# Tile context construction in the host wrapper: the whole kernel body is traced with linearized scheduling

A Trainium2 kernel in Tile, reviewed for correctness before it was run.

## The reference

~~~python
import math
import jax, jax.numpy as jnp
from jax import lax
import numpy as np
D_MODEL = 1024
BATCH = 1
SEQ = 512
DEPTH = 1
D_MIX = D_MODEL
D_HYENA = D_MIX // 2
D_ATTN = D_MIX - D_HYENA
HEAD_DIM = 64
N_HEADS = D_ATTN // HEAD_DIM
HYENA_ORDER = 2
SHORT_CONV = 3
FILTER_EMB = 33
FILTER_BANDS = (FILTER_EMB - 1) // 2
FILTER_WIDTH = 64
N_DIRS = 2
DECAY_TARGET = 1e-2
FAST_DECAY_PCT = 0.3
SLOW_DECAY_PCT = 1.5
DILATED_PATTERNS = ((128, 1), (512, 4), (2048, 16))
D_FF = 2816
RMS_EPS = 1e-6
NEG_INF = -1e30
kernel_name = "hybrid_hyena_dilated_attn_macaron_block"
def rmsnorm(x, g):
    xf = x.astype(jnp.float32)
    y = xf * lax.rsqrt(jnp.mean(xf * xf, axis=-1, keepdims=True) + RMS_EPS)
    return (y * g.astype(jnp.float32)).astype(x.dtype)
def swiglu(h, w_gate, w_up, w_down):
    return (jax.nn.silu(h @ w_gate) * (h @ w_up)) @ w_down
def alibi_slopes():
    return jnp.asarray(np.array([2.0 ** (-8.0 * (i + 1) / N_HEADS) for i in range(N_HEADS)], np.float32))
def short_conv(u, w, b):
    L = u.shape[1]
    r = SHORT_CONV // 2
    up = jnp.pad(u, ((0, 0), (r, r), (0, 0)))
    y = b
    for i in range(SHORT_CONV):
        y = y + up[:, i:i + L] * w[i]
    return y
def hyena_filters(L, fw1, fb1, fw2, fb2, fw3, fb3, fw_out, f_freq):
    t = jnp.linspace(0.0, 1.0, L, dtype=jnp.float32)[:, None]
    w = 2.0 * math.pi * jnp.arange(L, dtype=jnp.float32)[:, None] / L
    f = jnp.linspace(1e-4, FILTER_BANDS - 1, FILTER_BANDS, dtype=jnp.float32)[None, :]
    z = jnp.concatenate([t, jnp.cos(f * w), -jnp.sin(f * w)], axis=-1)
    freq = f_freq.astype(jnp.float32)
    h = jnp.sin(freq * (z @ fw1.astype(jnp.float32) + fb1.astype(jnp.float32)))
    h = jnp.sin(freq * (h @ fw2.astype(jnp.float32) + fb2.astype(jnp.float32)))
    h = jnp.sin(freq * (h @ fw3.astype(jnp.float32) + fb3.astype(jnp.float32)))
    k = (h @ fw_out.astype(jnp.float32)).reshape(L, HYENA_ORDER, N_DIRS, D_HYENA)
    max_decay = math.log(DECAY_TARGET) / FAST_DECAY_PCT
    min_decay = math.log(DECAY_TARGET) / SLOW_DECAY_PCT
    deltas = jnp.linspace(min_decay, max_decay, D_HYENA, dtype=jnp.float32)
    decay = jnp.exp(-t * jnp.abs(deltas)[None, :])
    return k * decay[:, None, None, :]
def bidir_long_conv(u, h_fwd, h_bwd, skip):
    L = u.shape[1]
    h_full = jnp.concatenate([h_fwd, jnp.zeros_like(h_fwd[:1]), h_bwd[:0:-1]], axis=0)
    Hf = jnp.fft.rfft(h_full, axis=0)
    U = jnp.fft.rfft(u, n=2 * L, axis=1)
    y = jnp.fft.irfft(U * Hf[None], n=2 * L, axis=1)[:, :L]
    return y + u * skip
def hyena_mixer(u3, conv_w, conv_b, fw1, fb1, fw2, fb2, fw3, fb3, fw_out, f_freq, f_skip):
    L = u3.shape[1]
    u = short_conv(u3.astype(jnp.float32), conv_w.astype(jnp.float32), conv_b.astype(jnp.float32))
    v, x1, x2 = jnp.split(u, 3, axis=-1)
    filt = hyena_filters(L, fw1, fb1, fw2, fb2, fw3, fb3, fw_out, f_freq)
    skip = f_skip.astype(jnp.float32)
    z = v
    for o, gate in enumerate((x1, x2)):
        z = gate * bidir_long_conv(z, filt[:, o, 0], filt[:, o, 1], skip[o])
    return z
def dilated_window_attention(q, k, v, window, dilation, slopes):
    B, S, H, Dh = q.shape
    R = window // (2 * dilation)
    Lsub = S // dilation
    nblk = -(-Lsub // R)
    Lp = nblk * R
    def to_sub(a):
        return a.reshape(B, Lsub, dilation, H, Dh).transpose(0, 2, 3, 1, 4)
    qs, ks, vs = to_sub(q), to_sub(k), to_sub(v)
    qs = jnp.pad(qs, ((0, 0), (0, 0), (0, 0), (0, Lp - Lsub), (0, 0)))
    pad_kv = ((0, 0), (0, 0), (0, 0), (R, Lp - Lsub + R), (0, 0))
    ks, vs = jnp.pad(ks, pad_kv), jnp.pad(vs, pad_kv)
    qb = qs.reshape(B, dilation, H, nblk, R, Dh)
    def band(a):
        ab = a.reshape(B, dilation, H, nblk + 2, R, Dh)
        return jnp.concatenate([ab[:, :, :, :nblk], ab[:, :, :, 1:nblk + 1], ab[:, :, :, 2:]], axis=4)
    kb, vb = band(ks), band(vs)
    scores = jnp.einsum('bdhnqc,bdhnkc->bdhnqk', qb, kb) / math.sqrt(Dh)
    qi = jnp.arange(nblk)[:, None, None] * R + jnp.arange(R)[None, :, None]
    kj = jnp.arange(nblk)[:, None, None] * R + jnp.arange(3 * R)[None, None, :] - R
    rel = kj - qi
    valid = (jnp.abs(rel) <= R) & (kj >= 0) & (kj < Lsub)
    alibi = -slopes[:, None, None, None] * (dilation * jnp.abs(rel)).astype(jnp.float32)[None]
    scores = jnp.where(valid, scores + alibi[None, None], NEG_INF)
    m = jnp.max(scores, axis=-1, keepdims=True)
    p = jnp.exp(scores - m)
    den = jnp.sum(p, axis=-1, keepdims=True)
    out = jnp.einsum('bdhnqk,bdhnkc->bdhnqc', p, vb) / den
    lse = (m + jnp.log(den))[..., 0]
    out = out.reshape(B, dilation, H, Lp, Dh)[:, :, :, :Lsub].transpose(0, 3, 1, 2, 4).reshape(B, S, H, Dh)
    lse = lse.reshape(B, dilation, H, Lp)[..., :Lsub].transpose(0, 3, 1, 2).reshape(B, S, H)
    return out, lse
def dilated_attention_mixer(a3):
    B, S, _ = a3.shape
    a3 = a3.astype(jnp.float32)
    q, k, v = [t.reshape(B, S, N_HEADS, HEAD_DIM) for t in jnp.split(a3, 3, axis=-1)]
    slopes = alibi_slopes()
    outs, lses = [], []
    for window, dilation in DILATED_PATTERNS:
        o, l = dilated_window_attention(q, k, v, window, dilation, slopes)
        outs.append(o)
        lses.append(l)
    wts = jax.nn.softmax(jnp.stack(lses, axis=0), axis=0)
    out = jnp.sum(wts[..., None] * jnp.stack(outs, axis=0), axis=0)
    return out.reshape(B, S, D_ATTN)
def setup_inputs(seed: int = 0) -> dict:
    key = jax.random.key(seed)
    ks = jax.random.split(key, 32)
    f32 = jnp.float32
    nrm = lambda k, shape, s: jax.random.normal(k, shape, f32) * s
    gain = lambda k, n: 1.0 + 0.02 * jax.random.normal(k, (n,), f32)
    D, F = D_MODEL, D_FF
    return {
        "x": jax.random.normal(ks[0], (BATCH, SEQ, D), f32),
        "ffn1_norm_g": gain(ks[1], D),
        "ffn1_w_gate": nrm(ks[2], (D, F), D ** -0.5),
        "ffn1_w_up": nrm(ks[3], (D, F), D ** -0.5),
        "ffn1_w_down": nrm(ks[4], (F, D), F ** -0.5),
        "mix_norm_g": gain(ks[5], D),
        "w_in": nrm(ks[6], (D, 3 * D_HYENA + 3 * D_ATTN), D ** -0.5),
        "hy_conv_w": nrm(ks[7], (SHORT_CONV, 3 * D_HYENA), SHORT_CONV ** -0.5),
        "hy_conv_b": nrm(ks[8], (3 * D_HYENA,), 0.02),
        "hy_filt_w1": nrm(ks[9], (FILTER_EMB, FILTER_WIDTH), FILTER_EMB ** -0.5),
        "hy_filt_b1": nrm(ks[10], (FILTER_WIDTH,), 0.1),
        "hy_filt_w2": nrm(ks[11], (FILTER_WIDTH, FILTER_WIDTH), FILTER_WIDTH ** -0.5),
        "hy_filt_b2": nrm(ks[12], (FILTER_WIDTH,), 0.1),
        "hy_filt_w3": nrm(ks[13], (FILTER_WIDTH, FILTER_WIDTH), FILTER_WIDTH ** -0.5),
        "hy_filt_b3": nrm(ks[14], (FILTER_WIDTH,), 0.1),
        "hy_filt_w_out": nrm(ks[15], (FILTER_WIDTH, HYENA_ORDER * N_DIRS * D_HYENA), 0.1 * FILTER_WIDTH ** -0.5),
        "hy_filt_freq": 1.0 + 0.1 * jax.random.normal(ks[16], (FILTER_WIDTH,), f32),
        "hy_filt_skip": nrm(ks[17], (HYENA_ORDER, D_HYENA), 0.5),
        "hy_out_norm_g": gain(ks[18], D_HYENA),
        "attn_out_norm_g": gain(ks[19], D_ATTN),
        "w_out": nrm(ks[20], (D_MIX, D), D_MIX ** -0.5),
        "ffn2_norm_g": gain(ks[21], D),
        "ffn2_w_gate": nrm(ks[22], (D, F), D ** -0.5),
        "ffn2_w_up": nrm(ks[23], (D, F), D ** -0.5),
        "ffn2_w_down": nrm(ks[24], (F, D), F ** -0.5),
        "final_norm_g": gain(ks[25], D),
    }
def reference(x, ffn1_norm_g, ffn1_w_gate, ffn1_w_up, ffn1_w_down, mix_norm_g, w_in,
              hy_conv_w, hy_conv_b, hy_filt_w1, hy_filt_b1, hy_filt_w2, hy_filt_b2,
              hy_filt_w3, hy_filt_b3, hy_filt_w_out, hy_filt_freq, hy_filt_skip,
              hy_out_norm_g, attn_out_norm_g, w_out, ffn2_norm_g, ffn2_w_gate, ffn2_w_up,
              ffn2_w_down, final_norm_g):
    for _ in range(DEPTH):
        x = x + 0.5 * swiglu(rmsnorm(x, ffn1_norm_g), ffn1_w_gate, ffn1_w_up, ffn1_w_down)
        h = rmsnorm(x, mix_norm_g)
        proj = h @ w_in
        y_hy = hyena_mixer(proj[..., :3 * D_HYENA], hy_conv_w, hy_conv_b,
                           hy_filt_w1, hy_filt_b1, hy_filt_w2, hy_filt_b2,
                           hy_filt_w3, hy_filt_b3, hy_filt_w_out, hy_filt_freq, hy_filt_skip)
        y_at = dilated_attention_mixer(proj[..., 3 * D_HYENA:])
        y = jnp.concatenate([rmsnorm(y_hy, hy_out_norm_g), rmsnorm(y_at, attn_out_norm_g)], axis=-1)
        x = x + (y.astype(x.dtype) @ w_out)
        x = x + 0.5 * swiglu(rmsnorm(x, ffn2_norm_g), ffn2_w_gate, ffn2_w_up, ffn2_w_down)
    return rmsnorm(x, final_norm_g)
_drawn_inputs = setup_inputs
def setup_inputs(seed=0):
    import zlib
    import numpy as np
    out = dict(_drawn_inputs(seed))
    spreads = {}
    factors = {'ffn1_norm_g': 4.625,
     'hy_out_norm_g': 6.678,
     'attn_out_norm_g': 5.939,
     'ffn2_norm_g': 8.0,
     'final_norm_g': 2.796}
    for name, (base, spread) in spreads.items():
        noise = np.random.default_rng([zlib.crc32(name.encode()), seed]).standard_normal(out[name].shape)
        drawn = base * np.exp(spread * noise) if base else spread * noise
        out[name] = __import__('jax').numpy.asarray(drawn.astype(out[name].dtype))
    for name, factor in factors.items():
        out[name] = (out[name] * factor).astype(out[name].dtype)
    return out
~~~

## The kernel before

This version passed the check below.

Parts that the change does not touch are left out, as marked.

~~~python
import math
from contextlib import ExitStack
import numpy as np
import concourse.bass as bass
import concourse.tile as tile
from concourse import mybir
from concourse.masks import make_identity
from concourse._compat import with_exitstack
F32 = mybir.dt.float32
F32R = mybir.dt.float32r
AF = mybir.ActivationFunctionType
ALU = mybir.AluOpType
PSUM = bass.MemoryType.PSUM
DRAM = bass.MemoryType.DRAM
P = 128
S = 512
D = 1024
DT = D // P
FF = 2816
FT = FF // P
HALF = FT // 2
C = 512
CT = C // P
HD = 64
NH = 8
EPS = 1e-6
BIG = 1e30
PAIRS = ((0, 2), (1, 3))
EMB = 33
FW = 64
CW = 256
NG1, NGM, NGH, NGA, NG2, NGF, NCW, NCB = 0, 8, 16, 20, 24, 32, 40, 76
NCOL = 88
WR, WB, HQ, SB, UC, ZB, X1B, UR = 2, 3, 3, 3, 3, 3, 3, 3
TWO_PI = 2.0 * math.pi
SLOW, AFR, NWARM = 1.05, 0.5, 12
LM, LH, LA, L2 = 4, 2, 1, 6
PQ, HB, HS = -0.5, -0.5, 0.3
# ... lines 39 to 50 left out
class Merge:
# ... lines 52 to 81 left out
    def run(self, until=None):
        while self.live and (until is None or until.t is None):
            best, moved = None, False
            for s in list(self.live):
                req = s[4]
                while req is not None and req[0] == "W" and req[1].t is not None:
                    s[3] = self.now = max(s[3], req[1].t)
                    self._step(s)
                    req, moved = s[4], True
                if req is None or req[0] == "W":
                    continue
# ... lines 93 to 120 left out
class Weights:
# ... lines 122 to 124 left out
    def load(self, i):
        if i < len(self.srcs) and i not in self.raw:
            self.raw[i] = self.g.wp.tile([P, 1024], F32, tag="wr", name="wr", bufs=WR)
            self.g.nc.sync.dma_start(self.raw[i], self.srcs[i])
    def start(self):
        k = 0 if 0 in self.raw else 1
        if k == 1:
            self.raw[0] = self.g.wp.tile([P, 1024], F32, tag="wr", name="wr", bufs=WR)
            self.hi[0] = self.g.wp.tile([P, 1024], F32R, tag="wh", name="wh", bufs=WB)
            self.lo[0] = self.g.wp.tile([P, 1024], F32R, tag="wl", name="wl", bufs=WB)
# ... lines 135 to 139 left out
    def high(self, i):
        if i < len(self.srcs) and i not in self.hi:
            self.load(i)
            self.hi[i] = self.g.wp.tile([P, 1024], F32R, tag="wh", name="wh", bufs=WB)
            self.g.nc.scalar.activation(self.hi[i], self.raw[i], AF.Copy)
    def low(self, i):
        if i < len(self.srcs) and i not in self.lo:
            self.high(i)
            self.lo[i] = self.g.wp.tile([P, 1024], F32R, tag="wl", name="wl", bufs=WB)
            self.g.nc.vector.tensor_tensor(out=self.lo[i], in0=self.raw[i],
                                           in1=self.hi[i].bitcast(F32), op=ALU.subtract)
    def early(self, pool, i, tiles):
        (h0, h1), (l0, l1) = self.hi[i], self.lo[i] = tuple(tiles[:2]), tuple(tiles[2:])
        self.raw[i] = None
        for k, (h, l) in enumerate(((h0, l0), (h1, l1))):
            w = pool.tile([P, S], F32, tag="sr", name="sr", bufs=2)
# ... lines 156 to 172 left out
def gained(g, src, col, pool=None):
    nc = g.nc
    if pool is None:
        hi = g.wp.tile([P, S], F32R, tag="xh", name="xh", bufs=DT)
        lo = g.wp.tile([P, S], F32R, tag="xl", name="xl", bufs=DT)
    else:
        hi, lo = (pool.tile([P, S], F32R, tag="X", name="yg", bufs=8) for _ in range(2))
# ... lines 180 to 184 left out
class SumSq:
    def __init__(self, g):
        self.g, self.acc, self.last = g, None, None
    def add(self, src, last=False):
        g = self.g
        if self.acc is None:
            self.acc = g.wp.tile([P, S], F32, tag="ssq", name="ssq", bufs=2)
            g.nc.scalar.activation(self.acc, src, AF.Square)
            return
        sq = g.wp.tile([P, S], F32, tag="sq", name="sq", bufs=2)
# ... lines 195 to 201 left out
    def rstd(self, n, lag, res, m, ev):
# ... lines 203 to 210 left out
        std = g.wp.tile([P, S], F32, tag="sq", name="std", bufs=2)
# ... lines 212 to 214 left out
        res["rb"] = g.wp.tile([P, S], F32, tag="rb", name="rb", bufs=1)
        nc.vector.reciprocal(res["rb"], std)
        m.fire(ev)
    def rstd_cols(self, n, lag, res, m, ev):
# ... lines 219 to 228 left out
        std = g.wp.tile([P, 4], F32, tag="std", name="std", bufs=2)
        nc.scalar.activation(std, pc[:, 0:4], AF.Sqrt, bias=g.eps, scale=1.0 / n)
        rc = g.wp.tile([P, 4], F32, tag="rc", name="rc", bufs=2)
# ... lines 232 to 239 left out
        res["rb"] = g.wp.tile([P, S], F32, tag="rb", name="rb", bufs=1)
# ... lines 241 to 243 left out
def spread(g, ps, col, n):
    g.nc.tensor.matmul(ps, col.to_broadcast([P, n]), g.ident, start=True, stop=True)
def psum(g, name):
    return g.ps.tile([P, S], F32, tag="ps", name=name)
def ffn(g, m, fp, xg, nrm, nev, done, tail=None):
    nc = g.nc
    evs = {}
    def evac(ft, pg, pu, ev):
# ... lines 252 to 254 left out
        z = fp.tile([P, S], F32, tag="z", name="z", bufs=2)
        u = fp.tile([P, S], F32, tag="u", name="u", bufs=2)
# ... lines 257 to 261 left out
        hi = fp.tile([P, S], F32R, tag="gh", name="gh", bufs=HALF)
        lo = fp.tile([P, S], F32R, tag="gl", name="gl", bufs=HALF)
# ... lines 264 to 325 left out
def split_tab(g, pool, name, src):
    nc = g.nc
    raw = g.wp.tile([P, 1024], F32, tag="wr", name="tabraw", bufs=WR)
    nc.sync.dma_start(raw, src)
    hi = pool.tile([P, 1024], F32R, tag=name + "h", name=name + "h", bufs=1)
    lo = pool.tile([P, 1024], F32R, tag=name + "l", name=name + "l", bufs=1)
# ... lines 332 to 334 left out
def sin_layer(g, pool, out, ps, n, b, fr):
    nc = g.nc
    a = pool.tile([P, S], F32, tag="ff", name="fa", bufs=1)
    t = pool.tile([P, S], F32, tag="dec", name="ft", bufs=1)
# ... lines 339 to 352 left out
def filters(g, m, pool, tpool, a, start, done):
# ... lines 354 to 358 left out
    fq = pool.tile([P, 4], F32, tag="fq", name="fq", bufs=1)
    nc.sync.dma_start(fq, a["fcol"])
    zt = pool.tile([P, S], F32, tag="fr", name="zt", bufs=1)
    nc.sync.dma_start(zt[:EMB], a["zpos"])
    w1 = pool.tile([P, FW], F32, tag="w1", name="w1", bufs=1)
    nc.sync.dma_start(w1[:EMB], a["fw1"])
    w2 = pool.tile([P, 3 * FW], F32, tag="w2", name="w2", bufs=1)
    nc.sync.dma_start(w2[:FW], a["fw23"])
    yield on_p(0.9, ps=1)
    ps = psum(g, "pf")
    nc.tensor.matmul(ps[:FW], w1[:EMB], zt[:EMB], start=True, stop=True)
    yield on_v(4.0, 6.0)
    h1 = pool.tile([P, S], F32, tag="fr", name="h1", bufs=1)
# ... lines 372 to 374 left out
    ps = psum(g, "pf")
    nc.tensor.matmul(ps[:FW], w2[:FW, 0:FW], h1[:FW], start=True, stop=True)
    yield on_v(4.0, 6.0)
    h2 = pool.tile([P, S], F32, tag="fr", name="h2", bufs=1)
# ... lines 379 to 381 left out
    ps = psum(g, "pf")
    nc.tensor.matmul(ps, w2[:FW, FW:3 * FW], h2[:FW], start=True, stop=True)
    yield on_v(4.0, 6.0)
    h3 = pool.tile([P, S], F32, tag="fr", name="h3", bufs=1)
# ... lines 386 to 388 left out
    hs = pool.tile([P, S], F32R, tag="hd", name="hd", bufs=1)
    hl = pool.tile([P, S], F32R, tag="fh", name="hl", bufs=1)
# ... lines 391 to 393 left out
    for o in range(2):
        wab = [pool.tile([P, C], F32, tag=t, name="fw", bufs=1) for t in ("fr", "ff")]
# ... lines 396 to 400 left out
        for op in (ALU.add, ALU.subtract):
            yield on_v(1.2, 1.0)
            w = pool.tile([P, C], F32, tag="dec", name="w", bufs=1)
            nc.vector.tensor_tensor(out=w, in0=wab[0], in1=wab[1], op=op)
            wh = pool.tile([P, C], F32R, tag="fwh", name="fwh", bufs=2)
            wl = pool.tile([P, C], F32R, tag="fwl", name="fwl", bufs=2)
            split_to(g, wh, wl, w)
            ws.append((wh, wl))
        sk = pool.tile([P, C], F32, tag="fr", name="sk", bufs=1)
        nc.sync.dma_start(sk[0:1], a["skip"][:, o * C:(o + 1) * C])
        acc = {}
        for r in range(4):
            dec = pool.tile([P, C], F32, tag="dec", name="dec", bufs=1)
            nc.sync.dma_start(dec, a["decay"][r])
            for i in (1, 0):
                yield on_p(0.43, ps=1)
                ps = psum(g, "pf")
                b = slice(r * P, (r + 1) * P)
                nc.tensor.matmul(ps, hs[:, b], ws[i][0], start=True, stop=False)
                nc.tensor.matmul(ps, hs[:, b], ws[i][1], start=False, stop=True)
                yield on_v(1.2, 1.2)
                f = pool.tile([P, C], F32, tag="ff", name="ff", bufs=1)
                nc.vector.tensor_tensor(out=f, in0=ps, in1=dec, op=ALU.mult)
                m.free(ps=1)
                if r == 0 and i == 1:
                    t0 = pool.tile([P, C], F32, tag="hn", name="t0", bufs=1)
# ... lines 427 to 432 left out
                fh = pool.tile([P, C], F32R, tag="fh", name="fh", bufs=1)
                fl = pool.tile([P, C], F32R, tag="fl", name="fl", bufs=1)
                nc.scalar.activation(fh, f, AF.Copy)
                nc.vector.tensor_tensor(out=fl, in0=f, in1=fh.bitcast(F32), op=ALU.subtract)
                for ii in ((i,) if r % 2 == 0 else (i, 1 - i)):
                    yield on_p(0.65, ps=1)
                    ps = psum(g, "pf")
                    t = slice((2 * r + ii) * P, (2 * r + ii + 1) * P)
                    mm3(nc, ps, (g.ftab[0][:, t], g.ftab[1][:, t]), (fh, fl), True, True)
                    yield on_v(0.6)
                    m.free(ps=1)
                    hp = lambda n: pool.tile([P, C], F32, tag="H", name="H" + n, bufs=8)
# ... lines 445 to 458 left out
        for i, row, slot, op, u, v in (
# ... lines 460 to 468 left out
            ho = pool.tile([P, C], F32, tag=("ff", "dec")[i], name="ho", bufs=1)
            nc.vector.tensor_tensor(out=ho, in0=acc[u], in1=acc[v], op=op)
            put(row, slot, ho)
            if row in (1, 2):
                hn = pool.tile([P, C], F32, tag="hn", name="hn", bufs=1)
# ... lines 474 to 497 left out
def spectrum(g, pool, z, hsrc, half, m, free, freed, zfree):
    nc, v = g.nc, g.nc.vector
    tt = lambda o, a, b, op: v.tensor_tensor(out=o, in0=a, in1=b, op=op)
    ADD, SUB, MUL = ALU.add, ALU.subtract, ALU.mult
    xt = lambda n: pool.tile([P, 2 * CW], F32, tag="X", name="X" + n, bufs=8)
    lo_, hi_ = slice(0, CW), slice(CW, 2 * CW)
    def fwd(r):
# ... lines 505 to 507 left out
        for i in range(2):
            t = slice((2 * r + i) * P, (2 * r + i + 1) * P)
            mm3(nc, ps[:, i * CW:(i + 1) * CW], (g.ftab[0][:, t], g.ftab[1][:, t]),
                (zz[0][:, b], zz[1][:, b]), True, True)
        return ps
    def hload(row):
        h = pool.tile([P, 2 * CW], F32, tag="hq", name="hq", bufs=HQ)
# ... lines 515 to 573 left out
    def parts(a, b):
        yield on_v(1.2, S=2)
        out = []
        for op in (ADD, SUB):
            s = xt("so")
            tt(v3(s), v3(a), b, op)
            sh = pool.tile([P, 2 * CW], F32R, tag="Sh", name="Sh", bufs=SB)
# ... lines 581 to 584 left out
        for s, sh in out:
            sl = pool.tile([P, 2 * CW], F32R, tag="Sl", name="Sl", bufs=SB)
# ... lines 587 to 606 left out
class Mixer:
# ... lines 608 to 638 left out
    def evac(self, ft, ps):
        g, nc = self.g, self.g.nc
        yield wait(self.nev)
        if ft < 12:
            yield on_v(0.6, 0.2, ur=1)
            u = self.hp.tile([P, 6 * P], F32, tag="ur", name="ur", bufs=UR)
# ... lines 645 to 647 left out
            out = (self.hp.tile([P, S], F32, tag="uc", name="uc", bufs=UC) if ft < 8 else
                   self.mid.tile([P, S], F32, tag="yh", name="yh", bufs=4))
# ... lines 650 to 655 left out
        t = self.mid.tile([P, S], F32, tag="qk", name="qk", bufs=8)
# ... lines 657 to 664 left out
    def vproj(self):
# ... lines 666 to 681 left out
        for b in range(4):
            self.v[b] = self.mid.tile([P, S], F32, tag="v", name="v", bufs=4)
# ... lines 684 to 693 left out
    def times(self, half, first):
# ... lines 695 to 700 left out
        for pr in range(2):
# ... lines 702 to 707 left out
            if first:
                zh = hp.tile([P, S], F32R, tag="zh", name="zh", bufs=ZB)
                zl = hp.tile([P, S], F32R, tag="zl", name="zl", bufs=ZB)
# ... lines 711 to 713 left out
            else:
                t = hp.tile([P, S], F32, tag="x1", name="x1", bufs=X1B)
# ... lines 716 to 719 left out
    def chain(self, half):
# ... lines 721 to 724 left out
        for req in spectrum(g, hp, self.z[half], g.hdram[0], half, self.m,
# ... lines 726 to 735 left out
            f = hp.tile([P, 6 * P], F32, tag="ur", name="zf", bufs=UR)[:, 0:S]
# ... lines 737 to 740 left out
            zh = hp.tile([P, S], F32R, tag="zh", name="zh", bufs=ZB)
            zl = hp.tile([P, S], F32R, tag="zl", name="zl", bufs=ZB)
# ... lines 743 to 746 left out
        for req in spectrum(g, hp, zn, g.hdram[1], half, self.m,
# ... lines 748 to 756 left out
            yt[pr] = hp.tile([P, 6 * P], F32, tag="ur", name="yt", bufs=UR)[:, 0:S]
# ... lines 758 to 776 left out
class Attention:
# ... lines 778 to 787 left out
    def prep_qk(self):
# ... lines 789 to 792 left out
        for pr in range(4):
            if pr % 2 == 0:
# ... lines 795 to 798 left out
                new = [vp.tile([P, S], F32R, tag=t, name="qks", bufs=ZB) for t in ("zh", "zl")
                       for _ in range(2)]
            else:
# ... lines 802 to 804 left out
                if xlq is None:
                    xlq = [wp.tile([P, S], F32R, tag="xl", name="qks", bufs=DT) for _ in range(4)]
# ... lines 807 to 818 left out
    def stock(self):
        m, g, vp = self.m, self.g, self.vp
        yield wait(self.mx.gev)
        self.pt = [g.wp.tile([P, S], F32, tag="xl", name="pt", bufs=DT) for _ in range(4)]
        m.free(pt=4)
        self.pe = [g.wp.tile([P, S], F32, tag="xh", name="pe", bufs=DT) for _ in range(8)]
        m.free(pe=8)
        yield on_v(0.0, 0.0, uc=3, x1=3)
        self.pe += [vp.tile([P, S], F32, tag=t, name="pe", bufs=n) for t, n in (("uc", UC), ("x1", X1B))
# ... lines 828 to 839 left out
    def pair(self, pr):
# ... lines 841 to 845 left out
        dn = vp.tile([P, 8], F32, tag="dn", name="dn", bufs=2)
        qh, ql, kh, kl = self.st[pr]
        def block(b, ps, pes):
            yield on_v(0.0, 0.0)
            col = lambda n: vp.tile([P, 1], F32, tag=n, name=n, bufs=8)
# ... lines 851 to 892 left out
            y = self.ya[pr] = self.mid.tile([P, S], F32, tag="qk", name="ya", bufs=8)
# ... lines 894 to 909 left out
    def out(self):
# ... lines 911 to 924 left out
        def evac(d, ps, last):
# ... lines 926 to 932 left out
            t = vp.tile([P, S], F32, tag="hq", name="wt", bufs=HQ)
# ... lines 934 to 965 left out
def body(ctx: ExitStack, tc: tile.TileContext, a: dict, out: bass.AP):
# ... lines 967 to 969 left out
    pool = lambda n, **k: tc.tile_pool(name=n, bufs=1, **k)
    over = dict(reuse_waits="tile")
    g.ps = ctx.enter_context(tc.tile_pool(name="ps", bufs=8, space=PSUM))
    g.wp = ctx.enter_context(pool("wp"))
    dp = ctx.enter_context(pool("dp", space=DRAM))
    g.hdram = [dp.tile([5, 2, P, 2 * CW], F32, tag=f"hd{o}", name=f"hdram{o}") for o in range(2)]
# ... lines 976 to 978 left out
    g.x = [g.wp.tile([P, S], F32, tag=f"x{d}", name=f"x{d}") for d in range(DT)]
    g.cols = g.wp.tile([P, NCOL], F32, tag="cols", name="cols")
    g.eps = g.wp.tile([P, 1], F32, tag="eps", name="eps")
    nc.vector.memset(g.eps, EPS)
    g.ones = g.wp.tile([P, P], F32, tag="ones", name="ones")
    nc.vector.memset(g.ones, 1.0)
    g.warm = warm = g.wp.tile([P, 1], F32, tag="warm", name="warm")
    nc.scalar.activation(warm, g.eps, AF.Silu)
    ps = psum(g, "warm")
    for _ in range(NWARM):
        nc.tensor.matmul(ps[:, 0:P], g.ones, g.ones, start=True, stop=True)
    g.w.start()
    nc.scalar.dma_start(g.cols, a["cols"])
# ... lines 992 to 996 left out
    g.ident = g.wp.tile([P, P], F32, tag="ident", name="ident")
# ... lines 998 to 1000 left out
    with pool("f1", **over) as fp:
# ... lines 1002 to 1015 left out
        xgm = []
        def done1(d):
            ssm.add(g.x[d])
            if d == DT - 3:
                nc.scalar.activation(warm, ssm.acc[:, 0:1], AF.Sqrt)
            xgm.append(gained(g, g.x[d], NGM + d))
        m.spawn(ffn(g, m, fp, xg, n1, nev, done1), 1)
        m.spawn(norm1(), 0)
        fdone = Event()
        left = ExitStack()
        st = left.enter_context(pool("st", **over))
        m.spawn(filters(g, m, flp, tp, a, nev, fdone), 0.5)
        m.run(until=fdone)
        right2.close()
        mid = right.enter_context(pool("mid", side="right", **over))
        def ahead():
            slots = [(t, n) for t, n in (("qk", 8), ("v", 4), ("yh", 4)) for _ in range(n)]
            for c in range(4):
                yield from g.w.early(st, n1w + c, [
                    mid.tile([P, S], F32R, tag=t, name="we", bufs=n) for t, n in slots[4 * c:4 * c + 4]])
        m.spawn(ahead(), 0.5)
        m.run()
        left.close()
    with pool("m1", **over) as hp:
        mx = Mixer(g, m, hp, mid, xgm)
        m.spawn(mx.gemms(), 5)
        g.nm = {}
        m.spawn(ssm.rstd_cols(D, LM, g.nm, m, mx.nev), 0)
        for half in range(2):
            m.spawn(mx.times(half, True), 3)
            m.spawn(mx.chain(half), half)
            m.spawn(mx.times(half, False), 4)
        ss2 = SumSq(g)
        vp = hp
        at = Attention(g, m, vp, mid, mx, a)
        def squares():
            yield wait(at.xev)
            for d in range(DT):
                yield on_v(0.0, 1.4)
                with tc.issue_after(g.rounded.ins):
                    ss2.add(g.x[d])
        m.spawn(at.prep_qk(), PQ)
        m.spawn(at.out(), 20)
        m.spawn(at.stock(), HB)
        m.spawn(at.biases(), HB)
        for pr in range(4):
            m.spawn(at.pair(pr), at.prio[pr])
        m.run()
    right.close()
    with pool("f2", **over) as fp:
        ss3 = SumSq(g)
        n2, nev = {}, Event()
        gain = lambda d: g.cols[:, NGF + d:NGF + d + 1]
        sq = {}
        pc = []
        def done2(d):
            ss3.add(g.x[d])
            nc.scalar.activation(g.x[d], g.x[d], AF.Copy, scale=gain(d))
            if d == DT - 4:
                nc.scalar.activation(warm, ss3.acc[:, 0:1], AF.Sqrt)
        def tail(d, th, ps):
            hs = slice(th * CW, (th + 1) * CW)
            x = g.x[d][:, hs]
            if d == DT - 2:
                yield on_p(0.4, 0.0, ps=1)
                pc.append(psum(g, "pc"))
                for b in range(2):
                    bs = slice((2 * th + b) * P, (2 * th + b + 1) * P)
                    nc.tensor.matmul(pc[th][:, b:b + 1], ss3.acc[:, bs], g.ones[:, 0:1],
                                     start=b == 0, stop=False)
            yield on_v(0.35)
            nc.vector.scalar_tensor_tensor(out=x, in0=ps[:, 0:CW], scalar=0.5, in1=x,
                                           op0=ALU.mult, op1=ALU.add)
            m.free(ps=1)
            yield on_v(0.0, 0.4)
            sq[d] = g.wp.tile([P, S], F32, tag="sq", name="sq", bufs=2)
            nc.scalar.activation(sq[d][:, 0:CW], x, AF.Square)
            yield on_p(0.3)
            for b in range(2):
                nc.tensor.matmul(pc[th][:, b:b + 1], sq[d][:, b * P:(b + 1) * P],
                                 g.ones[:, 0:1], start=False, stop=d == DT - 1 and b == 1)
            if d < DT - 1:
                return
            yield on_v(0.3, 0.6)
            std = g.wp.tile([P, 4], F32, tag="std", name="std", bufs=2)
            nc.scalar.activation(std[:, 0:2], pc[th][:, 0:2], AF.Sqrt, bias=g.eps, scale=1.0 / D)
            rc = g.wp.tile([P, 4], F32, tag="rc", name="rc", bufs=2)
            nc.vector.reciprocal(rc[:, 0:2], std[:, 0:2])
            yield on_p(0.5, 0.2, ps=1)
            pb = psum(g, "pb")
            for b in range(2):
                spread(g, pb[:, b * P:(b + 1) * P], rc[:, b:b + 1], P)
            for c in range(DT // 2):
                yield on_v(0.7)
                o = g.wp.tile([P, 2, CW], F32, tag="xh", name="o", bufs=DT)
                for i in range(2):
                    e = 2 * c + i
                    if e < DT - 2:
                        nc.vector.tensor_tensor(out=o[:, i], in0=g.x[e][:, hs], in1=pb[:, 0:CW], op=ALU.mult)
                    else:
                        nc.vector.scalar_tensor_tensor(out=o[:, i], in0=g.x[e][:, hs], scalar=gain(e),
                                                       in1=pb[:, 0:CW], op0=ALU.mult, op1=ALU.mult)
                (nc.sync if c % 2 else nc.scalar).dma_start(
                    out[2 * c:2 * c + 2, :, hs].rearrange("d p s -> p d s"), o)
            m.free(ps=2)
        m.spawn(ffn(g, m, fp, at.x2, n2, nev, done2, tail), 1)
        def norm2():
            yield from squares()
            yield from ss2.rstd(D, L2, n2, m, nev)
        m.spawn(norm2(), 0)
        m.run()
def ffn_weights(a, n):
    out = []
    for h in range(2):
        for f in range(h * HALF, (h + 1) * HALF):
            out += [a[f"w{n}g"][f], a[f"w{n}u"][f]]
        out += [a[f"w{n}d"][h * HALF + c] for c in range(HALF)]
    return out
def mixer_weights(a):
    win = lambda r: [a["win"][i] for i in r]
    return (win(range(0, 8)) + [a["winv"][c] for c in range(4)] + win(range(12, 20))
            + win(range(8, 12)) + [a["wout"][c] for c in range(8)])
def _order():
    return np.concatenate([np.arange(P) * 4 + r for r in range(4)])
def _constants():
    f = np.float32
    t = _order()
    k = np.arange(P)
    fwd = np.zeros((P, 8, P))
    inv = np.zeros((P, 8, P))
    for r in range(4):
        th = 2 * np.pi * ((2 * k[None, :] + 1) * (4 * np.arange(P)[:, None] + r) % 2048) / 2048
        fwd[:, 2 * r], fwd[:, 2 * r + 1] = np.cos(th), -np.sin(th)
        inv[:, 2 * r], inv[:, 2 * r + 1] = np.cos(th).T, -np.sin(th).T
    step = np.arange(S, dtype=f) / f(S - 1)
    lin = step.copy()
    lin[-1] = 1.0
    bands = (EMB - 1) // 2
    bs = np.arange(bands, dtype=f) / f(bands - 1)
    fr = f(1e-4) * (f(1.0) - bs) + f(bands - 1) * bs
    fr[-1] = bands - 1
    w = (f(2.0 * math.pi) * np.arange(S, dtype=f)) / f(S)
    ang = (fr[None, :] * w[:, None]).astype(f)
    z = np.concatenate([lin[:, None], np.cos(ang), -np.sin(ang)], axis=1).astype(f)
    lo, hi = math.log(1e-2) / 1.5, math.log(1e-2) / 0.3
    cs = np.arange(C, dtype=f) / f(C - 1)
    deltas = f(lo) * (f(1.0) - cs) + f(hi) * cs
    deltas[-1] = hi
    decay = np.exp(-lin[:, None] * np.abs(deltas)[None, :]).astype(f) / f(512.0)
    rel = np.abs(t[:, None] - t[None, :])
    mult = (rel <= 64) * 1 + ((rel % 4 == 0) & (rel <= 256)) * 1 + ((rel % 16 == 0) & (rel <= 1024)) * 1
    negb = np.empty((NH, S, S), f)
    for h in range(NH):
        slope = 2.0 ** (-8.0 * (h + 1) / NH)
        negb[h] = np.where(mult > 0, slope * rel - np.log(np.maximum(mult, 1)), BIG)
    return {
        "ftab": fwd.reshape(P, 8 * P).astype(f), "itab": inv.reshape(P, 8 * P).astype(f),
        "zpos": np.ascontiguousarray(z[t].T), "decay": decay[t].reshape(4, P, C),
        "negb": negb.reshape(NH, 4, P, S),
    }
def _layout(i):
    n = {k: np.asarray(v) for k, v in i.items()}
    t = _order()
    o = dict(_constants())
    o["xT"] = n["x"][0][t].T.reshape(DT, P, S)
    def stationary(w):
        k, m = w.shape
        return w.reshape(k // P, P, m // P, P).transpose(2, 1, 0, 3)
    def down(w):
        b = w.reshape(2, HALF, P, DT, P).transpose(0, 3, 1, 2, 4)
        b = b.reshape(2 * DT * HALF // 8, 8, P, P)
        return b.transpose(0, 2, 1, 3).reshape(-1, P, 1024)
    for f in ("1", "2"):
        o[f"w{f}g"] = stationary(n[f"ffn{f}_w_gate"]).reshape(FT, P, 1024)
        o[f"w{f}u"] = stationary(n[f"ffn{f}_w_up"]).reshape(FT, P, 1024)
        o[f"w{f}d"] = down(n[f"ffn{f}_w_down"])
    o["win"] = stationary(n["w_in"][:, :5 * C]).reshape(20, P, 1024)
    o["winv"] = n["w_in"][:, 5 * C:].reshape(4, 2, P, C).transpose(0, 2, 1, 3).reshape(4, P, 1024)
    wo = n["w_out"].reshape(2, CT, P, DT // 2, 2, P).transpose(0, 3, 2, 4, 1, 5)
    o["wout"] = wo.reshape(DT, P, 1024)
    col = lambda v: v.reshape(-1, P).T
    o["cols"] = np.concatenate(
        [col(n[k]) for k in ("ffn1_norm_g", "mix_norm_g", "hy_out_norm_g", "attn_out_norm_g",
                             "ffn2_norm_g", "final_norm_g")]
        + [col(n["hy_conv_w"][j]) for j in range(3)] + [col(n["hy_conv_b"])], axis=1)
    o["fcol"] = np.stack([np.concatenate([n[k], n[k]]) for k in
                          ("hy_filt_freq", "hy_filt_b1", "hy_filt_b2", "hy_filt_b3")], axis=1)
    o["fw1"] = n["hy_filt_w1"]
    o["fw23"] = np.concatenate([n["hy_filt_w2"], n["hy_filt_w3"], n["hy_filt_w3"]], axis=1)
    o["fwo"] = n["hy_filt_w_out"].reshape(FW, 2, 2, C).transpose(1, 2, 0, 3).reshape(2, P, C)
    o["skip"] = n["hy_filt_skip"].reshape(1, 2 * C)
    return {k: np.ascontiguousarray(v) for k, v in o.items()}
def kernel(**inputs):
    import concourse.bacc as bacc
    from concourse.bass_utils import run_bass_kernel_spmd
    arrays = _layout(inputs)
    nc = bacc.Bacc("TRN2", target_bir_lowering=False, num_devices=1)
    aps = {k: nc.dram_tensor(k, v.shape, mybir.dt.from_np(v.dtype), kind="ExternalInput").ap()
           for k, v in arrays.items()}
    out = nc.dram_tensor("out", (DT, P, S), F32, kind="ExternalOutput").ap()
    with tile.TileContext(nc) as tc:
        body(tc, aps, out)
    r = run_bass_kernel_spmd(nc, [arrays], core_ids=[0])
    got = np.asarray(r.results[0]["out"]).reshape(D, S).T
    y = np.empty((1, S, D), np.float32)
    y[0, _order()] = got
    return y
~~~

## The change

The body already decides its own instruction order: `Merge` interleaves the generators by an engine-time model and by resource counts. The change asks Tile to keep that traced order by passing `linearize=True`, instead of letting its priority heap reorder ready work. Arithmetic, layouts, pools and buffer counts stay the same. The emitted schedule should then match the one that `Merge` planned.

~~~diff
--- before.py
+++ after.py
@@ -1212,9 +1212,9 @@
     nc = bacc.Bacc("TRN2", target_bir_lowering=False, num_devices=1)
     aps = {k: nc.dram_tensor(k, v.shape, mybir.dt.from_np(v.dtype), kind="ExternalInput").ap()
            for k, v in arrays.items()}
     out = nc.dram_tensor("out", (DT, P, S), F32, kind="ExternalOutput").ap()
-    with tile.TileContext(nc) as tc:
+    with tile.TileContext(nc, linearize=True) as tc:
         body(tc, aps, out)
     r = run_bass_kernel_spmd(nc, [arrays], core_ids=[0])
     got = np.asarray(r.results[0]["out"]).reshape(D, S).T
     y = np.empty((1, S, D), np.float32)
~~~

## The check

The check is the build for the chip, then a run in the instruction-level simulator with its race detector on. The run must end, and the outputs must be finite and agree with the reference within bounds. The ways it can end:

A. it passes
B. a data race: two accesses to the same memory (SBUF, PSUM or DRAM) that nothing orders, a PSUM bank conflict among them
C. a semaphore race: a wait that different increments can meet, or an increment or clear that is not ordered with a wait and can change what the wait sees
D. deadlock or hang: instructions wait on each other for ever, whether the build finds the cycle, the simulator stops, or the run times out
E. NaN or inf turns up in an output or on the way
F. wrong values: finite, but they differ from the reference by more than the check allows
G. a read of memory that was never written or still holds another tile's data, or an access out of bounds
H. the build refuses the kernel: no space, an operand or instruction that the hardware rules do not allow, or a check of the builder such as low-precision accumulation
I. the chip stops the program with an error

## The review, before the run

The diff touches one line, `with tile.TileContext(nc, linearize=True) as tc:`. No operand, shape, dtype, constant or DRAM layout changes. Taking the flag by its name, instructions go out in the order in which they are traced. The question is whether that order is feasible with the same slot counts.

**Data order.** Tile derives RAW, WAR and WAW edges from the traced order, so the traced order satisfies all of them. `issue_after(g.rounded.ins)` points back to an instruction already traced. A stricter order removes overlap and adds no race. Semaphores are still generated by Tile.

**PSUM.** Eight banks, tag `ps`. Users reserve with `ps=1` or more, and `m.free` follows the last reader in the trace or comes just before it with no yield between. In `tail`, `pc[th]` starts the bank with `start=b == 0` and then accumulates. Traced order keeps that clear first. Safe.

**Numerics and uninitialised reads.** The arithmetic is that of the passing version. A different order could not leave a tile unwritten, because every reader follows its writer in the trace.

**Slots.** This is the real risk. A tile takes a slot at its first write, and an old slot is released only after all accessors of the old tile. Suppose the trace holds a new first write W before the last reader R of the tile it must replace. The heap can run R ahead of W, so the earlier version tolerates this. A linear order cannot: W waits for R, and R stands behind W.

Tags that look closed:
- `fr`, `ff`, `dec`, `fh`, `hn` with one buffer: used in sequence inside `filters`, each last reader traced before the next tile.
- `gh`/`gl` with 11 buffers: the second half should follow the first half's down matmuls.
- `xh`/`xl` with 8: `done1` should come after all gate and up matmuls; `stock` waits for `mx.gev`, and 4 `pt` plus 4 `qks` make 8.
- `uc`, `x1`, `ur`, `Sh`/`Sl`: visible counts in `on_v(..., uc=3, x1=3)`, `ur=1`, `S=2`.
- `mid` opens after `m.run(until=fdone)` and `right2.close()`, so the memory it reuses has all its accessors traced.

Tags with no count visible:
- **`wr`, WR = 2.** `Weights.load` is a plain function that writes a `wr` tile by DMA, outside `Merge`'s accounting. Its readers are the activation in `high(i)` and the subtract in `low(i)`, which may be traced later. `split_tab` draws on the same two slots: `raw = g.wp.tile([P, 1024], F32, tag="wr", name="tabraw", bufs=WR)`, then at once `nc.sync.dma_start(raw, src)`.
- Worked out: if the weight stream has loaded i+1 and i+2 and not yet traced `low(i+1)`, two slots are held. A table load traced there is a third first write for two slots. The heap would run the pending `high` and `low` first; the linear order stops. The same holds if one step traces `load(i+3)` before `low(i+1)`.
- **`hq` (3) and `X` (8)** are shared by two interleaved `chain` generators and by `yg` and `wt`. Any count is in lines not shown.
- **`dn` (2)** is shared by four `pair` generators at different priorities. A third pair started early would invert it.
- **`z`/`u` (2)** are shared by concurrent `evac` generators, and up to four can hold PSUM pairs.
- **`rb` (1)** is safe only if every reader of the old norm is traced before the next `rstd`.

A single inversion anywhere makes a cycle, which the build reports. If every such tag is traced without one, the kernel simply runs with less overlap and passes.

**Least trust:** `wr`, shared by the uncounted weight prefetch and `split_tab`. A double-buffered prefetch naturally keeps both slots held.

Chances: A 0.40, B 0.01, C 0.01, D 0.51, E 0.01, F 0.01, G 0.01, H 0.03, I 0.01.

Forecast: D.

## The result

The version deadlocked.

~~~text
DeadlockException: Deadlock detected!
Tile tabraw_461 (needed by I-462, InstDMACopy from kernel.py::329) is waiting for a slot of tag 'wr' of pool 'wp' (bufs=2); all of that tag's slots are held by wr_396, wr_428.
If the tiles on a line above must be live at the same time, raise bufs= for their tag or give some of them another tag.
  line 1216, in kernel: with tile.TileContext(nc, linearize=True) as tc:
~~~

## Why

**Code order.** The waiter is `tabraw_461`. The message ties it to kernel.py line 329. Counting from the marker that ends at line 325, line 329 is `nc.sync.dma_start(raw, src)` in `split_tab`. That DMA is the tile's first write, so it is where the tile needs its slot.

The holders, `wr_396` and `wr_428`, carry the name `wr`. That name is given to the tiles made in `Weights.load` and `Weights.start`. The numbers 461 and 462 run on from tile to instruction, so they read as trace order. Both holders then come before the table load. They already hold slots, so both have been written.

**What keeps the slots held.** A slot goes back only when every access to its tile has finished. The visible readers of a raw weight are `g.nc.scalar.activation(self.hi[i], self.raw[i], AF.Copy)` in `high`, and the subtract in `low` with `in0=self.raw[i]`. `load`, `high` and `low` are separate calls, so a load can be traced well before the subtract that finishes with it. For each holder, at least one such access must come after I-462 in the trace. This is inferred: with strict order, everything before I-462 had been issued, and the slots were still held.

**The cycle.** `WR` is 2, and `split_tab` takes its tile from the same `tag="wr"` in `g.wp`. Two weights hold both slots, and the table load is a third first write.

- I-462 waits for the release of one of `wr_396` or `wr_428`.
- The release waits for a read of that tile traced after I-462.
- With `linearize=True` as the result shows it acting, that read may not be placed before I-462.

No instruction can be placed, and the build reports a deadlock.

**Why the earlier version passed.** The tiles, tags and traced program are the same. Without the flag, Tile leaves the table load waiting and issues other ready work, including the pending reads. A slot comes free and the load goes on. The traced order was never feasible with two slots, and the reordering hid that.

**Repair.** The smallest one with a run behind it is to go back to `with tile.TileContext(nc) as tc:`, since that version passed. It removes the cycle because the reads may again be issued ahead of the DMA. It does not make the traced order feasible by itself.

To keep the flag, the table load could be given a slot outside the weight stream, for example (not run):

`raw = g.wp.tile([P, 1024], F32, tag="tab", name="tabraw", bufs=1)`

This costs 4 KiB per partition. It suffices for this tag only if each table's readers are traced before the next table's load. Raising `WR` to 3 would clear this one wait if no line left out uses `WR` to load weights further ahead (not run).

**Not settled.** The output does not say which reads were outstanding, which weight index each holder carries, or where `split_tab` was called. It is not shown whether SBUF has the room. The build stopped at its first deadlock, so other shared tags such as `hq`, `X`, `dn` or `rb` may hold the same inversion behind it.

## On a chip

No program came out of the build, so nothing reached a chip. The cycle lies in the single order that the build imposed: the Trainium skill's page "Trainium Architecture — The Big Picture" says that each engine has its own instruction stream and that engines synchronize only through semaphores, so a DMA waiting on the sync queue would not by itself hold back the ScalarE and VectorE reads that free the slot. The dependencies themselves can be met, as the passing version shows; a chip run of this order is not shown.

## The review in hindsight

The review was right in the letter and in the place. The deciding step was to ask of each tag whether a new first write is traced before the last reader of the tile it must replace, in the words "W waits for R, and R stands behind W." It then picked `wr` because `Weights.load` writes its tile by a plain call outside the resource counts of `Merge`, and because `split_tab` draws on the same two slots.

Its worked case, two weights loaded with `low` not yet traced and then a table load as "a third first write for two slots", matches the message: `tabraw` waiting, two `wr` tiles holding. The other suspects (`hq`, `X`, `dn`, `z`/`u`, `rb`) are neither confirmed nor cleared, since the build stopped at `wr`. The 0.40 left on A reflects call sites that are not printed. No real flaw shows.

## What to carry to other kernels

When a change takes away the scheduler's freedom to reorder, the traced order must be feasible with the existing slot counts. For each tag, walk the trace and check that no first write comes before the last reader of the tile whose slot it needs. Look first at tags shared between a prefetch stream and a one-off user, where the prefetch may hold every buffer. A pass with reordering allowed does not show that the traced order is feasible.
